# A change to a kernel

A Trainium2 kernel in raw Bass. Each change is traced through the code before it is run; then its result is given, and at the end why.

## The inputs

From the reference program:

~~~python
D_MODEL = 1024
BATCH = 1
SEQ = 256
DEPTH = 1
CHUNK = 64
Q_BLOCK = 128
N_MEM = 256
EPS = 1e-6
SB_HD = 128
SB_HEADS = D_MODEL // SB_HD
SB_W = SB_HEADS * SB_HD
ML_HEADS = 4
ML_HD = D_MODEL // ML_HEADS
ML_W = ML_HEADS * ML_HD
X_HEADS = 4
X_HD = D_MODEL // X_HEADS
X_W = X_HEADS * X_HD
CONV_W = 4
D_FF = 4 * D_MODEL
N_BRANCH = 3
IN_SIZES = (SB_W, SB_W, SB_W, ML_W, ML_W, ML_W, ML_W, ML_HEADS, ML_HEADS, X_W, N_BRANCH * D_MODEL)
IN_SPLITS = tuple(int(v) for v in np.cumsum(IN_SIZES)[:-1])
N_IN = int(sum(IN_SIZES))
HEAD_DIM = 64
N_ATT_HEADS = 12
ATT_WIDTH = N_ATT_HEADS * HEAD_DIM
DILATED_PATTERNS = ((128, 1), (512, 4), (2048, 16))
ATT_BLOCK = 128
SSM_EXPAND = 2
SSM_INNER = SSM_EXPAND * D_MODEL
SSM_HEAD_DIM = 64
SSM_HEADS = SSM_INNER // SSM_HEAD_DIM
SSM_GROUPS = 8
SSM_STATE = 128
SSM_CONV = 4
SSM_CHUNK = 128
CONV_DIM = SSM_INNER + 2 * SSM_GROUPS * SSM_STATE
FFN_HIDDEN = 4 * D_MODEL
N_BRANCHES = 2
IN_PROJ_WIDTH = sum(IN_SPLITS_2)
def setup_inputs(seed=0):
    out = dict(first_inputs(seed))
    for name, value in second_inputs(seed + 1).items():
        if name != "x":
            out[name + "_2"] = value
    return out
def setup_inputs(seed=0):
    import zlib
    import numpy as np
    out = dict(_drawn_inputs(seed))
    spreads = {}
    factors = {'g_mix': 3.634,
     'b_gate': 8.0,
     'conv_b': 64.0,
     'ml_norm_g': 40.872,
     'g_mem': 8.0,
     'q_norm_g': 8.0,
     'k_norm_g': 8.0,
     'g_mlp': 8.453,
     'b_gate_2': 200.0,
     'conv_b_2': 200.0,
     'norm_mix_pre_w_2': 8.0,
     'dt_bias_2': 3.97,
     'd_skip_2': 64.0,
     'ssm_norm_w_2': 64.0,
     'norm_mix_post_w_2': 64.0,
     'norm_ffn_pre_w_2': 64.0,
     'norm_ffn_post_w_2': 64.0,
     'a_log_2': 3.349}
    for name, (base, spread) in spreads.items():
        noise = np.random.default_rng([zlib.crc32(name.encode()), seed]).standard_normal(out[name].shape)
        drawn = base * np.exp(spread * noise) if base else spread * noise
        out[name] = jnp.asarray(drawn.astype(out[name].dtype))
    for name, factor in factors.items():
        out[name] = (out[name] * factor).astype(out[name].dtype)
    return out
~~~

## The kernel

This version passes the check below. Parts that the changes do not touch are left out, as marked.

~~~python
import concourse.bass as bass
from concourse import mybir
from contextlib import ExitStack
FP32 = mybir.dt.float32
FP32R = mybir.dt.float32r
ALU = mybir.AluOpType
ACT = mybir.ActivationFunctionType
AXX = mybir.AxisListType.X
P = 128
T = 256
D = 1024
KT = D // P
# ... lines 13 to 22 left out
    before = [sum(filled[v] for v in range(u % SLOTS, u, SLOTS)) for u in range(len(filled))]
# ... lines 24 to 35 left out
H0, M0, Y0 = 0, 8, 16
YSB, YML, YX = Y0, Y0 + 8, Y0 + 16
YAT, YSS = Y0, Y0 + 6
U0 = 8
SQ = 4400
# ... lines 41 to 64 left out
def build(nc, a, out):
    ctx = ExitStack()
    with ctx:
# ... lines 68 to 70 left out
        def S(name):
            if name not in sems:
                sems[name] = ctx.enter_context(nc.semaphore(name))
            return sems[name]
# ... lines 75 to 79 left out
        res = sb("res", [P, KT, T])
        mix = sb("mix", [P, KT, T])
        cst = sb("cst", [P, 3 * P + 2 * 384])
        ident, ones, later = (cst[:, n * P:(n + 1) * P] for n in range(3))
# ... lines 84 to 89 left out
        arena = sb("arena", [P, 7600])
        ps = ctx.enter_context(nc.psum_tensor("ps", [P, 8, 512], FP32))
        col = param_columns()
        def cells(at, *dims):
            n = 1
            for d in dims:
                n *= d
            v = arena[:, at:at + n]
            if len(dims) == 2:
                return v.rearrange("p (a b) -> p a b", a=dims[0])
            if len(dims) == 3:
                return v.rearrange("p (a b c) -> p a b c", a=dims[0], b=dims[1])
            return v
        def bank(b, *dims):
            v = ps[:, b, :]
            if len(dims) == 3:
                return v[:, 0:dims[0] * dims[1] * dims[2]].rearrange("p (a b c) -> p a b c", a=dims[0], b=dims[1])
            if len(dims) == 2:
                return v[:, 0:dims[0] * dims[1]].rearrange("p (a b) -> p a b", a=dims[0])
            return v[:, 0:dims[0]]
# ... lines 110 to 113 left out
        def need(eng, name, n):
            if n > 0:
                eng.wait_ge(S(name), n)
# ... lines 117 to 138 left out
        def split_hi(act, u):
            s, n = u % SLOTS, u // SLOTS
            act.wait_ge(S(f"w_in{s}"), n * 32 + (32 if s else 0))
            need(act, f"unit{s}", n)
# ... lines 143 to 148 left out
        def finished(eng, u):
            eng.wait_ge(S(f"unit{u % SLOTS}"), u // SLOTS + 1)
# ... lines 151 to 156 left out
        def products(pe, u, o, at, tok, nk=KT, out_=None, start=True, stop=True, lo=None):
            s = u % SLOTS
            dst = unit_bank(u)[:, o] if out_ is None else out_
            for k in range(nk):
# ... lines 161 to 163 left out
                for m, (wt, xt) in enumerate(((w_hi, x_hi), (w_hi, x_lo), (w_lo, x_hi))):
# ... lines 165 to 168 left out
                    last = nc.tensor.matmul(dst, l, r, start=start and k == 0 and m == 0,
                                            stop=stop and k == nk - 1 and m == 2)
            return last
        def thin_products(dst, c0, n, at):
            for k in range(KT):
                c = slice(k * 40 + c0, k * 40 + c0 + n)
                for m, (wt, xt) in enumerate(((thin_hi, x_hi), (thin_hi, x_lo), (thin_lo, x_hi))):
                    last = nc.tensor.matmul(dst, wt[:, c], xt[:, at + k, :], start=k == 0 and m == 0,
                                            stop=k == KT - 1 and m == 2)
            return last
        memt = cells(5120, KT, T)
        c_kq, c_v, c_sq, c_r, c_kqn, c_p, c_pT = (cells(0, 4, T), cells(1024, 2, T), cells(1536, 4, T), cells(2560, 2, T),
                                                  cells(3072, 4, T), cells(4096, 2, T), cells(4608, 2, T))
        g_out, g_arow, g_bsum, g_top, g_one = (cells(5120, 2, T)[0:4], *(cells(n, T)[0:4] for n in (5632, 5888, 6144, 6400)))
        g_lf, g_zf, g_zi = (cells(n, T)[0:4] for n in (6656, 6912, 7168))
        s_q, s_k, s_v, s_e, s_p, s_n, s_ls = (cells(0, 2, T), cells(512, 2, T), cells(1024, 2, T), cells(1536, 2, 384),
                                              cells(2304, 2, 384), cells(3072, 2, 384), cells(3840, 2, 384))
        m_qkp, m_cv, m_v, m_o = cells(4608, 4, 260), cells(5648, 4, T), cells(6672, 2, T), cells(0, 2, T)
        m_bc, m_w, m_sc, m_e, m_hm, m_sq, m_r = (cells(512, 2, T), cells(1024, 384), cells(1408, 384), cells(1792, T),
                                                 cells(2048, 2, T), cells(2560, 2, T), cells(3072, T))
        gt = cells(3344, 2, T)
        a_q, a_k, a_v, a_bias, a_p, a_pT = (cells(0, 2, T), cells(512, 2, T), cells(6144, 2, T), cells(1536, 4, 384),
# ... lines 191 to 197 stand in the diff
        def conv_tiles(i):
            return [2 * i, 2 * i + 1, 2 * i + 8, 2 * i + 9]
        def ssm_tiles(i):
            return [2 * i, 2 * i + 1, i + 16, i + 24]
        def U(stage, i, n=0, per=1):
            return BASE[stage] + per * i + n
# ... lines 204 to 208 left out
        def _(sp):
            def quarters(dst, src, name):
                for n in (0, 4):
                    sp.dma_start(dst[:, n:n + 4], src[:, n:n + 4]).then_inc(S(f"{name}{n}"), 16)
            def gated(stage, w, wp, gate):
                for i in range(4):
                    load(sp, U(stage, i, 0, 2), halves(w, 0, i * CW + gate))
                    load(sp, U(stage, i, 1, 2), halves(wp, 0, i * CW))
            def plain(stage, w, n):
                for i in range(n):
                    load(sp, U(stage, i), halves(w, 0, i * CW))
            def deep(stage, w):
                for i in range(16):
                    load(sp, U(stage, i), halves(w, i % 4 * KT, i // 4 * CW))
            quarters(memt, a["mem_t"], "mem_in")
            for i in range(4):
# ... lines 225 to 228 left out
                if i == 0:
                    load(sp, k, mem_k[::-1])
                    quarters(res[:, :, :], a["x_t"], "x_in")
# ... lines 232 to 243 left out
            gated("gx", w_in, a["w_x_proj"][0], GATE + 2 * D)
            gated("gs", w_in, a["w_sb_proj"][0], GATE)
            gated("gm", w_in, a["w_ml_proj"][0], GATE + D)
            plain("out", a["w_out"][0], 4)
            plain("up", a["w_ff1"][0], 16)
            deep("down", a["w_ff2"][0])
# ... lines 250 to 257 left out
            for i in range(4):
                load(sp, U("ga", i, 0, 2), halves(w_in2, 0, i * CW + GATE2))
                load(sp, U("ga", i, 1, 2), halves(a["w_att_proj_2"][0], 0, i * CW, 6))
# ... lines 261 to 264 left out
            plain("out2", a["w_out_2"][0], 4)
            plain("up2", a["w_up_2"][0], 16)
            deep("down2", a["w_down_2"][0])
            sp.wait_ge(S("y_ready"), 4)
            sp.dma_start(out[0].rearrange("(t p) d -> p t d", p=P), cells(0, 2, D)).then_inc(S("y_out"), 16)
            sp.wait_ge(S("y_out"), 16)
        @block.gpsimd
        def _(pool):
            nc.gpsimd.memset(eps, EPS).then_inc(S("eps"), 1)
            nc.gpsimd.memset(ones, 1.0).then_inc(S("ones"), 1)
# ... lines 275 to 278 left out
            for j in range(4):
                need(pool, "m_hm", j)
                pool.dma_start(m_bc, a["rows"][0:2, j:j + 1, :].rearrange("r h t -> (r h) t").partition_broadcast(P))\
                    .then_inc(S("m_bc"), 16)
            pool.wait_ge(S("dt_rows"), 1)
            pool.dma_start(a["rows"][2], t_acs).then_inc(S("dt_out"), 16)
            pool.wait_ge(S("dt_out"), 16)
# ... lines 286 to 292 stand in the diff
        @block.scalar
        def _(act):
            ahead = iter(range(len(FILLED)))
            chain = Chain(act, S("act_chain"))
            A = nc.scalar.activation
            def inv_rms(dst, src, n):
                chain(A(dst, src, ACT.Ln, bias=eps, scale=1.0 / n))
                return A(dst, dst, ACT.Exp, scale=-0.5)
            def tables():
                act.preload_act_table_set("natural_log_exp_and_others")
            def evac(u, dst, func=ACT.Copy):
                finished(act, u)
                A(dst, unit_bank(u), func).then_inc(taken(u), 1)
            def split():
                split_hi(act, next(ahead))
# ... lines 308 to 325 left out
            for b in range(4):
                v = slice(2 * b, 2 * b + 2)
                act.wait_ge(S(f"x_in{b // 2 * 4}"), 16)
                A(mix[:, v], res[:, v], ACT.Square).then_inc(S("x_sq"), 1)
            split()
            act.wait_ge(S("x_ss"), 1)
            inv_rms(cells(4096, T), bank(7, T), D).then_inc(S("x_rs"), 1)
            split()
            for b in range(4):
                act.wait_ge(S("x_n"), b + 1)
                A(rows(x_hi, H0 + 2 * b, 2), mix[:, 2 * b:2 * b + 2], ACT.Copy).then_inc(S("x_hi"), 1)
# ... lines 337 to 354 left out
            def cross(i, j):
                k, q, _ = cross_units(j)
                evacuated(act, k)
                evacuated(act, q)
                A(c_sq, c_kq, ACT.Square).then_inc(S("c_sq"), 1)
# ... lines 360 to 465 left out
            def mixed(i, n):
                act.wait_ge(S("p_used"), n + 2)
                A(rows(x_hi, 2 * i + M0, 2), rows(mix, 2 * i, 2), ACT.Copy).then_inc(S("mix_hi"), 1)
            def gated(stage, i, k, n, b_gate="b_gate"):
                split()
                gate(U(stage, i, 0, 2), 2 * i + k, n, b_gate)
                split()
# ... lines 473 to 488 left out
            def squares(src, at):
                A(rows(cells(SQ, KT, T), at, 2), rows(src, at, 2), ACT.Square).then_inc(S("n_sq"), 1)
# ... lines 491 to 505 left out
            def hidden(stage, c0):
                for c in range(16):
# ... lines 508 to 513 left out
                    A(rows(x_hi, 2 * c + U0, 2), cells(1024 + 512 * (c % 2), 2, T), ACT.Copy).then_inc(S("f_hi"), 1)
            def deep(dst, done0, stop):
                for b in range(16):
                    if b < stop:
                        split()
                    if b % 4 == 3:
                        act.wait_ge(S(f"deep{b // 4 % 2}"), b // 8 + done0 + 2)
                        squares(dst, b // 4 * 2)
            hidden("up", 0)
            deep(res, 0, 16)
            inverse(1)
            for b in range(4):
                act.wait_ge(S("n_t"), b + 1)
                high(cells(2048, KT, T), "norm_mix_pre_w_2", b)
            A(neg_a, a_log, ACT.Exp).then_inc(S("dt_a"), 1)
            A(thin_hi, tab[:, 0:40 * KT], ACT.Copy).then_inc(S("thin_hi"), 1)
            def step_sizes():
                act.wait_ge(S("dt_b"), 1)
                chain(A(t_sp, t_z, ACT.Abs))
                chain(A(t_sp, t_sp, ACT.Exp, scale=-1.0))
# ... lines 534 to 541 left out
            def att_turned(j):
                act.wait_ge(S("a_t"), j + 1)
                A(a_pT, ps[:, 3:7, 0:384], ACT.Copy).then_inc(S("a_pt"), 1)
            def att_out(j):
                act.wait_ge(S("a_y"), j + 1)
                A(rows(x_hi, 2 * j + YAT, 2), bank(7, 2, T), ACT.Copy).then_inc(S("a_hi"), 1)
# ... lines 548 to 560 left out
            def ssm_tap(i):
                evacuated(act, U("ssm", i, 0, 3))
                evacuated(act, U("ssm", i, 1, 3))
                need(act, "d_L", i)
                first_tap(d_xp, d_cv, "_2", ssm_tiles(i)).then_inc(S("d_c0"), 1)
# ... lines 566 to 574 stand in the diff
                                 bias=acs[:, s, 4 * j + h:4 * j + h + 1], scale=-1.0)
                last.then_inc(S("d_d"), 1)
            def ssm_decay(j):
                act.wait_ge(S("d_d"), j + 1)
                A(d_ec, d_ec, ACT.Exp, scale=-1.0).then_inc(S("d_e"), 1)
            def ssm_square(j):
                act.wait_ge(S("d_y"), j + 1)
                A(d_sq, d_y, ACT.Square).then_inc(S("d_sq"), 1)
            def ssm_norm(j):
                act.wait_ge(S("d_ss"), j + 1)
                inv_rms(d_r, bank(6, T), T).then_inc(S("d_r"), 1)
            def ssm_out(j):
                act.wait_ge(S("d_yn"), j + 1)
                A(rows(x_hi, 2 * j + YSS, 2), d_y, ACT.Copy).then_inc(S("d_hi"), 1)
            att_exps(2)
            split()
            act.wait_ge(S("m_pad"), 2)
# ... lines 592 to 601 stand in the diff
            split()
# ... lines 603 to 617 stand in the diff
            gated("ga", 1, 0, 13, "b_gate_2")
            ssm_square(7)
            gated("ga", 2, 0, 14, "b_gate_2")
            tables()
            ssm_norm(7)
            ssm_out(7)
            gated("ga", 3, 0, 15, "b_gate_2")
            for i in range(4):
                gate(U("gq", i, 0, 3), 2 * i + 8, 16 + i, "b_gate_2")
                for _ in range(3):
# ... lines 628 to 630 left out
            for b in range(4):
                if b < 3:
                    split()
                evacuated(act, U("out2", b))
                squares(mix, 2 * b)
            inverse(2)
            for b in range(4):
                act.wait_ge(S("r_post"), b + 1)
                high(res, "norm_ffn_pre_w_2", b)
                squares(res, 2 * b)
# ... lines 641 to 643 left out
            deep(mix, 2, 14)
            inverse(4)
            for b in range(2):
                act.wait_ge(S("end_t"), 2 * b + 2)
                A(cells(0, 2, D)[:, 1, 512 * b:512 * b + 512], bank(5 + b, 512), ACT.Copy).then_inc(S("y_ready"), 1)
        @block.vector
        def _(dve):
            ahead = iter(range(len(FILLED)))
            chain = Chain(dve, S("dve_chain"))
            V = nc.vector
            tt, ts, stt = V.tensor_tensor, V.tensor_scalar, V.scalar_tensor_tensor
            def split():
                split_lo(dve, next(ahead))
            def evac(u, dst):
                finished(dve, u)
                V.tensor_copy(dst, unit_bank(u)).then_inc(taken(u), 1)
# ... lines 660 to 662 left out
            def low(at, src, hi_name, n, lo_name, k=2):
                dve.wait_ge(S(hi_name), n)
                tt(rows(x_lo, at, k), src, rows(x_hi, at, k).bitcast(FP32), ALU.subtract).then_inc(S(lo_name), 1)
            for n, name in enumerate(("p_used", "q_proj", "deep0", "deep1")):
                V.memset(small[:, 200 + n:201 + n], 0.0).then_inc(S(name), 1)
            for b in range(4):
                v = slice(2 * b, 2 * b + 2)
                dve.wait_ge(S(f"mem_in{b // 2 * 4}"), 16)
                tt(cells(2048, KT, T)[:, v], memt[:, v], memt[:, v], ALU.mult).then_inc(S("mem_sq"), 1)
# ... lines 672 to 678 left out
            for n in (0, 4):
                dve.wait_ge(S("w_hi0_half" if n == 0 else "w_hi0"), 1)
                tt(w_lo[:, 0, n:n + 4], raw[:, 0, n:n + 4], w_hi[:, 0, n:n + 4].bitcast(FP32), ALU.subtract)\
                    .then_inc(S("w_lo0_half" if n == 0 else "w_split0"), 1)
            next(ahead)
            for b in range(4):
                dve.wait_ge(S("x_sq"), b + 1)
                tt(mix[:, 2 * b], mix[:, 2 * b], mix[:, 2 * b + 1], ALU.add).then_inc(S("x_pair"), 1)
            def cross_k(i):
# ... lines 688 to 691 left out
                tt(c_kq[:, 0:2], unit_bank(u), bc(mem_row, 2), ALU.mult).then_inc(taken(u), 1)
# ... lines 693 to 697 left out
            for b in range(4):
                for k in (2 * b, 2 * b + 1):
                    last = stt(mix[:, k], res[:, k], pc("g_mix", k), cells(4096, T), ALU.mult, ALU.mult)
                last.then_inc(S("x_n"), 1)
            split()
            for b in range(4):
                low(H0 + 2 * b, mix[:, 2 * b:2 * b + 2], "x_hi", b + 1, "x_lo")
            dve.wait_ge(S("tab"), 16)
            dve.wait_ge(S("thin_hi"), 1)
            tt(thin_lo, tab[:, 0:40 * KT], thin_hi.bitcast(FP32), ALU.subtract).then_inc(S("thin_lo"), 1)
# ... lines 708 to 710 left out
            def gate_inputs():
                dve.wait_ge(S("g_z"), 1)
                ts(g_zi, bank(7, 2, T)[0:4, 0], b_i, None, ALU.add)
                ts(g_zf, bank(7, 2, T)[0:4, 1], b_f, None, ALU.add).then_inc(S("g_b"), 1)
                dve.wait_ge(S("g_b"), 1)
            def gate_rows():
                chain(V.memset(g_one, 1.0))
                dve.wait_ge(S("g_sp"), 1)
                chain(stt(g_lf, g_zf, 0.0, g_lf, ALU.min, ALU.subtract))
                chain(V.tensor_tensor_scan(g_bsum, g_one, g_lf, 0.0, ALU.mult, ALU.add))
                chain(tt(g_arow, g_zi, g_bsum, ALU.subtract))
                chain(V.tensor_tensor_scan(g_top, g_arow, g_arow, 0.0, ALU.max, ALU.max))
# ... lines 723 to 728 stand in the diff
                    g = pc(("k_norm_g", "q_norm_g")[n // 2], n % 2)
                    last = stt(c_kqn[:, n], c_kq[:, n], g, c_r[:, n // 2], ALU.mult, ALU.mult)
                last.then_inc(S("c_n"), 1)
                dve.wait_ge(S("c_n"), j + 1)
                if i < 4:
# ... lines 734 to 739 left out
                chain(V.tensor_reduce(cx[:, 4:6], bank(4, 2, T), AXX, ALU.max, negate=True))
# ... lines 741 to 744 left out
                chain(V.reciprocal(cx[:, 6:8], cx[:, 2:4]))
# ... lines 746 to 762 left out
            def stick_rest(j):
                z = ps[:, 3:5, 0:384]
                dve.wait_ge(S("s_abs"), j + 1)
                chain(ts(s_n, z, P ** -0.5, 0.0, ALU.mult, ALU.max))
                dve.wait_ge(S("s_sp"), j + 1)
                chain(tt(s_n, s_n, s_p, ALU.add))
                chain(stt(s_ls, z, P ** -0.5, s_n, ALU.mult, ALU.subtract))
                tt(diagonals(s_n, 2), diagonals(s_n, 2), bc(diagonals(strict3, 1), 2), ALU.mult).then_inc(S("s_nm"), 1)
            def stick_later(j):
                dve.wait_ge(S("s_lt"), j + 1)
                tt(s_ls, s_ls, ps[:, 5:7, 0:384], ALU.subtract).then_inc(S("s_la"), 1)
                dve.wait_ge(S("s_A"), j + 1)
                tt(diagonals(s_p, 2), diagonals(s_p, 2), bc(diagonals(strict3, 1), 2), ALU.mult).then_inc(S("s_Am"), 1)
# ... lines 776 to 784 left out
            def conv(pad, dst, name, tiles, stride):
                for m in range(1, 4):
                    if m > 1:
                        chain(last)
                    for n in range(4):
                        last = stt(dst[:, n], pad[:, n, m:m + T], pc("conv_w" + name, tiles[n] + stride * m),
                                   dst[:, n], ALU.mult, ALU.add)
# ... lines 792 to 795 left out
            def mlstm_weights(j):
                dve.wait_ge(S("m_bc"), 16 * j + 16)
                for s, (lo, hi, at) in enumerate(((0, T, 0), (P, T, T))):
                    last = ts(m_w[:, at:at + hi - lo], m_bc[:, 0, lo:hi], acol[:, s, j:j + 1], 0.0, ALU.add, ALU.min)
                last.then_inc(S("m_w0"), 1)
                dve.wait_ge(S("m_w"), j + 1)
                chain(tt(diagonals(m_w, 1), diagonals(m_w, 1), diagonals(incl3, 1), ALU.mult))
# ... lines 803 to 805 left out
            def mlstm_divide(j):
                dve.wait_ge(S("m_den"), j + 1)
                dve.wait_ge(S("m_e"), j + 1)
                chain(stt(m_r, bank(4, T), -1.0, m_e, ALU.mult, ALU.max))
                chain(tt(m_r, m_r, bank(4, T), ALU.max))
                chain(V.reciprocal(m_r, m_r))
                dve.wait_ge(S("m_num"), j + 1)
                tt(m_hm, bank(5, 2, T), bc(m_r, 2), ALU.mult).then_inc(S("m_hm"), 1)
            def mlstm_scale(j):
# ... lines 815 to 817 left out
                chain(last)
            def mlstm_gate(j):
                dve.wait_ge(S("m_o"), j + 1)
                tt(m_hm, m_hm, m_o, ALU.mult).then_inc(S("m_y"), 1)
# ... lines 822 to 833 left out
            for i in range(1, 4):
# ... lines 835 to 838 left out
                split()
                split()
                mlstm_divide(i - 1)
                mlstm_conv(i)
# ... lines 843 to 851 stand in the diff
                finished(dve, u)
                tt(gt, gt, unit_bank(u), ALU.mult).then_inc(taken(u), 1)
                evacuated(dve, u)
                if first:
                    V.tensor_copy(dst, gt).then_inc(S("p_used"), 1)
                else:
                    tt(dst, dst, gt, ALU.add).then_inc(S("p_used"), 1)
                if n is not None:
                    low(2 * i + M0, dst, "mix_hi", n, "mix_lo")
            mlstm_weights(3)
            gated("gx", 0, True)
            mlstm_scores(3)
            gated("gx", 1, True)
            mlstm_divide(3)
            gated("gx", 2, True)
            mlstm_scale(3)
            mlstm_gate(3)
            gated("gx", 3, True)
            for i in range(4):
                gated("gs", i, False)
            for i in range(4):
                gated("gm", i, False, i + 1)
            def lower(src, g, b, splits):
                for k in (2 * b, 2 * b + 1):
# ... lines 876 to 882 stand in the diff
                        split()
                    finished(dve, u)
                    d = dst[:, 2 * b:2 * b + 2]
                    last = tt(d, d, unit_bank(u), ALU.add) if add else V.tensor_copy(d, unit_bank(u))
# ... lines 887 to 892 stand in the diff
                v = slice(2 * b, 2 * b + 2)
                tt(cells(2048, KT, T)[:, v], src[:, v], bc(rs_row(), 2), ALU.mult).then_inc(S("n_t"), 1)
            def added(g, b, before):
                dve.wait_ge(S("n_t"), before + b + 1)
# ... lines 897 to 903 stand in the diff
                    u = U(stage, c)
                    f, q = cells(512 * (c % 2), 2, T), cells(1024 + 512 * (c % 2), 2, T)
                    evacuated(dve, u)
                    chain(tt(q, f, bc(rs_row(), 2), ALU.mult))
# ... lines 908 to 914 stand in the diff
                    if b % 4 == 3:
                        c = b // 4
                        finished(dve, U(stage, b))
# ... lines 918 to 926 stand in the diff
                if b < 3:
                    scaled(1, res, b + 1)
                lower(nt, "norm_mix_pre_w_2", b, 1)
            chain(V.memset(t_one, 1.0))
            dve.wait_ge(S("dt_a"), 1)
            chain(ts(neg_a, neg_a, -1.0, None, ALU.mult))
            dve.wait_ge(S("thin_hi"), 2)
            tt(thin_lo, tab[:, 0:40 * KT], thin_hi.bitcast(FP32), ALU.subtract).then_inc(S("thin_lo"), 1)
            def step_sizes():
                dve.wait_ge(S("dt_z"), 1)
                ts(t_z, bank(4, T)[0:32], dtb, None, ALU.add).then_inc(S("dt_b"), 1)
                dve.wait_ge(S("dt_b"), 1)
                dve.wait_ge(S("dt_sp"), 1)
                chain(stt(t_dt, t_z, 0.0, t_sp, ALU.max, ALU.add))
                chain(ts(t_la, t_dt, neg_a, None, ALU.mult))
                V.tensor_tensor_scan(t_acs, t_one, t_la, 0.0, ALU.mult, ALU.add).then_inc(S("dt_rows"), 1)
# ... lines 943 to 946 left out
            def att_logits(j):
                dve.wait_ge(S("a_bias"), 16 * j + 16)
                dve.wait_ge(S("a_l"), j + 1)
                stt(a_p, ps[:, 3:7, 0:384], 0.125, a_bias, ALU.mult, ALU.add).then_inc(S("a_b"), 1)
# ... lines 951 to 953 left out
            def att_weights(j):
                dve.wait_ge(S("a_p"), j + 1)
                chain(V.reciprocal(ax[:, 16:24], ax[:, 8:16]))
                for t, v in enumerate((slice(0, P), slice(P, 384))):
                    r = bc(ax[:, 16 + 4 * t:20 + 4 * t], v.stop - v.start, 2)
                    last = tt(a_p[:, :, v], a_p[:, :, v], r, ALU.mult)
                last.then_inc(S("a_pn"), 1)
            def att_low(j):
                low(2 * j + YAT, bank(7, 2, T), "a_hi", j + 1, "a_lo")
# ... lines 963 to 978 left out
            def ssm_inputs(j):
                dve.wait_ge(S("d_cb"), j + 1)
                tt(d_cb, bank(3, 384), incl3, ALU.mult)
                for t in range(2):
# ... lines 983 to 989 stand in the diff
                need(dve, "d_lo", j)
                for c in range(2):
                    last = ts(d_y[:, c], d_cv[:, c], skip[:, 2 * j + c:2 * j + c + 1], None, ALU.mult)
                last.then_inc(S("d_s"), 1)
            def ssm_gate(j):
                dve.wait_ge(S("d_yp"), j + 1)
                dve.wait_ge(S("d_s"), j + 1)
                chain(tt(d_y, d_y, bank(5, 2, T), ALU.add))
                evacuated(dve, U("ssm", j, 2, 3))
                tt(d_y, d_y, d_z, ALU.mult).then_inc(S("d_y"), 1)
            def ssm_conv(i):
                dve.wait_ge(S("d_c0"), i + 1)
                conv(d_xp, d_cv, "_2", ssm_tiles(i), 32).then_inc(S("d_cv"), 1)
            def ssm_scale(j):
                dve.wait_ge(S("d_r"), j + 1)
                for c in range(2):
                    last = stt(d_y[:, c], d_y[:, c], pc("ssm_norm_w_2", 2 * j + c), d_r, ALU.mult, ALU.mult)
                last.then_inc(S("d_yn"), 1)
            def ssm_low(j):
                low(2 * j + YSS, d_y, "d_hi", j + 1, "d_lo")
            att_logits(2)
            split()
            V.memset(d_xp[:, :, 0:3], 0.0).then_inc(S("m_pad"), 1)
# ... lines 1013 to 1038 stand in the diff
            ssm_scale(7)
            ssm_low(7)
            gated("ga", 3, True)
            for i in range(4):
                for _ in range(3):
                    split()
                evacuated(dve, U("gq", i, 0, 3))
                finished(dve, U("gq", i, 2, 3))
                tt(gt, gt, ps[:, 3:5, 0:T], ALU.mult).then_inc(S("q_proj"), 1)
                dve.wait_ge(S("q_proj"), i + 2)
# ... lines 1049 to 1055 stand in the diff
                    scaled(2, mix, b + 1)
# ... lines 1057 to 1067 stand in the diff
                    scaled(4, mix, b + 1)
                added("norm_ffn_post_w_2", b, 8).then_inc(S("end"), 1)
            for b in range(2):
                dve.wait_ge(S("end_t"), 2 * b + 1)
                V.tensor_copy(cells(0, 2, D)[:, 0, 512 * b:512 * b + 512], bank(3 + b, 512)).then_inc(S("y_ready"), 1)
        @block.tensor
        def _(pe):
            FP, TOK = False, True
            def mm(o, l, r, start=True, stop=True):
                return nc.tensor.matmul(o, l, r, start=start, stop=stop)
            def tr(o, i):
                return nc.tensor.transpose(o, i, ident[0:i.shape[0], 0:i.shape[0]])
            def begin(u):
                need(pe, f"bank{u % SLOTS}", BANKED[u])
                pe.wait_ge(S(f"w_split{u % SLOTS}"), u // SLOTS + 1)
            def half(u, o, at, tok=FP, nk=KT, lo=None):
                if o == 0:
                    begin(u)
                last = products(pe, u, o, at, tok, nk, lo=lo)
                if o == 1:
                    last.then_inc(S(f"unit{u % SLOTS}"), 1)
            def unit(u, at, tok=FP, nk=KT, lo=None):
                half(u, 0, at, tok, nk, lo)
                half(u, 1, at, tok, nk)
            def first_unit():
                for o in range(2):
                    dst = unit_bank(0)[:, o]
                    cols = slice(o * P, (o + 1) * P)
                    for k in range(KT):
                        pe.wait_ge(S("mem_hi"), k // 2 + 1)
                        pe.wait_ge(S("w_hi0" if k // 4 else "w_hi0_half"), 1)
                        nc.tensor.matmul(dst, w_hi[:, 0, k, cols], x_hi[:, M0 + k, :], start=k == 0, stop=False)
                    for k in range(KT):
                        pe.wait_ge(S("mem_lo"), k // 2 + 1)
                        nc.tensor.matmul(dst, w_hi[:, 0, k, cols], x_lo[:, M0 + k, :], start=False, stop=False)
                    for k in range(KT):
                        pe.wait_ge(S("w_split0" if k // 4 else "w_lo0_half"), 1)
                        last = nc.tensor.matmul(dst, w_lo[:, 0, k, cols], x_hi[:, M0 + k, :],
                                                start=False, stop=k == KT - 1)
                last.then_inc(S("unit0"), 1)
            pe.wait_ge(S("ones"), 1)
            for b in range(4):
                pe.wait_ge(S("mem_sq"), b + 1)
                for k in (2 * b, 2 * b + 1):
                    last = mm(bank(6, T), ones, cells(2048, KT, T)[:, k], k == 0, k == KT - 1)
            last.then_inc(S("mem_ss"), 1)
            first_unit()
            for b in range(4):
                pe.wait_ge(S("x_pair"), b + 1)
                last = mm(bank(7, T), ones, mix[:, 2 * b], b == 0, b == 3)
# ... lines 1118 to 1127 left out
                    last = thin_products(bank(7, 2, T)[0:4, part], 4 * part, 4, H0)
                last.then_inc(S("g_z"), 1)
            def gate_columns():
                pe.wait_ge(S("g_rows"), 1)
                for t in range(2):
# ... lines 1133 to 1141 stand in the diff
                for t in range(2):
                    for d in range(2):
                        last = mm(bank(4, 2, T)[:, t], c_kqn[:, 2 + d, t * P:(t + 1) * P], c_kqn[:, d], d == 0, d == 1)
                last.then_inc(S("c_lg"), 1)
            def cross_turn(j):
# ... lines 1147 to 1151 left out
            def cross_values(j):
                pe.wait_ge(S("c_pt"), j + 1)
                evacuated(pe, cross_units(j)[2])
                for d in range(2):
                    for m in range(2):
                        last = mm(bank(6, 2, T)[:, d], c_v[:, m, d * P:(d + 1) * P], c_pT[:, m], m == 0, m == 1)
                last.then_inc(S("c_y"), 1)
            _, q, v = cross_units(0)
            unit(v, M0, TOK)
            unit(q, H0, FP, lo=("x_lo", 0, 2))
            for i in range(1, 5):
                k, q, v = (U("cross", i, n, 3) for n in range(3))
                mem = M0 if i < 4 else H0
                half(k, 0, mem)
# ... lines 1166 to 1168 left out
                half(k, 1, mem)
                half(q, 0, H0)
                cross_logits(i - 1)
                half(q, 1, H0)
                half(v, 0, mem, TOK)
                cross_turn(i - 1)
                half(v, 1, mem, TOK)
# ... lines 1176 to 1178 left out
            def stick_logits(j):
                evacuated(pe, U("stick", j, 0, 3))
                evacuated(pe, U("stick", j, 1, 3))
                for h in range(2):
                    mm(bank(3 + h, 384)[:, 0:T], s_k[:, h, 0:P], s_q[:, h, :])
                    last = mm(bank(3 + h, 384)[:, T:384], s_k[:, h, P:T], s_q[:, h, P:T])
                last.then_inc(S("s_z"), 1)
            def stick_sums(j):
                pe.wait_ge(S("s_nm"), j + 1)
                for h in range(2):
                    mm(bank(5 + h, 384)[:, 0:T], later, s_n[:, h, 0:T], True, False)
                    mm(bank(5 + h, 384)[:, P:T], ones, s_n[:, h, T:384], False, True)
                    last = mm(bank(5 + h, 384)[:, T:384], later, s_n[:, h, T:384])
# ... lines 1192 to 1208 left out
            def mlstm_scores(j):
# ... lines 1210 to 1212 left out
                for d in range(2):
                    last = mm(bank(3, 384)[:, T:384], m_cv[:, 2 + d, P:T], m_cv[:, d, P:T], d == 0, d == 1)
                last.then_inc(S("m_s"), 1)
            def mlstm_values(j):
                pe.wait_ge(S("m_sc"), j + 1)
                evacuated(pe, U("mlstm", j, 2, 4))
                mm(bank(4, T), ones, m_sc[:, 0:T], True, False)
                mm(bank(4, T)[:, P:T], ones, m_sc[:, T:384], False, True).then_inc(S("m_den"), 1)
                for d in range(2):
                    mm(bank(5, 2, T)[:, d], m_v[:, 0, d * P:(d + 1) * P], m_sc[:, 0:T], True, False)
                    last = mm(bank(5, 2, T)[:, d, P:T], m_v[:, 1, d * P:(d + 1) * P], m_sc[:, T:384], False, True)
                last.then_inc(S("m_num"), 1)
            def mlstm_sums(j):
                pe.wait_ge(S("m_sq"), j + 1)
                for d in range(2):
                    last = mm(bank(6, T), ones, m_sq[:, d], d == 0, d == 1)
                last.then_inc(S("m_ss"), 1)
            q, k, v, o = (U("mlstm", 0, n, 4) for n in range(4))
            half(q, 0, H0)
            stick_logits(3)
            half(q, 1, H0)
            unit(k, H0)
            stick_sums(3)
            unit(v, H0, TOK)
            stick_values(3)
            unit(o, H0)
            for i in range(1, 4):
                q, k, v, o = (U("mlstm", i, n, 4) for n in range(4))
                unit(q, H0)
                mlstm_scores(i - 1)
                unit(k, H0)
                half(v, 0, H0, TOK)
                mlstm_values(i - 1)
                half(v, 1, H0, TOK)
                half(o, 0, H0)
                mlstm_sums(i - 1)
                half(o, 1, H0)
            def gated(stage, i, at, nk=KT):
                unit(U(stage, i, 0, 2), H0)
                unit(U(stage, i, 1, 2), at, FP, nk)
            pe.wait_ge(S("c_lo"), 4)
            gated("gx", 0, YX)
            mlstm_scores(3)
            gated("gx", 1, YX)
            mlstm_values(3)
            gated("gx", 2, YX)
            mlstm_sums(3)
            gated("gx", 3, YX)
            pe.wait_ge(S("s_lo"), 4)
            for i in range(4):
                gated("gs", i, YSB)
            pe.wait_ge(S("m_lo"), 4)
# ... lines 1265 to 1273 stand in the diff
                for b in range(16):
                    u, c = U(stage, b), b // 4
                    begin(u)
                    pe.wait_ge(S("f_lo"), 8 * done0 + 4 * (b % 4 + 1))
                    if b % 4 == 0:
                        pe.wait_ge(S(f"deep{c % 2}"), c // 2 + done0 + 1)
                    for o in range(2):
                        last = products(pe, u, o, U0 + KT * (b % 4), FP, out_=bank(3 + c % 2 * 2 + o, T),
                                        start=b % 4 == 0, stop=b % 4 == 3)
                    last.then_inc(S(f"unit{u % SLOTS}"), 1)
            unit(U("out", 0), M0, lo=("mix_lo", 0, 2))
            unit(U("out", 1), M0)
            norm(0, 0)
            unit(U("out", 2), M0)
            norm(0, 1)
            unit(U("out", 3), M0)
            half(U("up", 0), 0, H0, lo=("n_lo", 0, 1))
            norm(0, 2)
            half(U("up", 0), 1, H0)
            norm(0, 3)
            for i in range(1, 16):
                unit(U("up", i), H0)
            deep("down", 0)
# ... lines 1297 to 1309 left out
            def att_logits(j):
# ... lines 1311 to 1314 left out
                for h in range(4):
                    o, c = head(h)
                    mm(bank(3 + h, 384)[:, 0:P], a_q[o, c, 0:P], a_k[o, c, 0:P])
                    last = mm(bank(3 + h, 384)[:, P:384], a_q[o, c, P:T], a_k[o, c, :])
                last.then_inc(S("a_l"), 1)
            def att_turn(j):
# ... lines 1321 to 1324 left out
                last.then_inc(S("a_t"), 1)
            def att_values(j):
                pe.wait_ge(S("a_pt"), j + 1)
                evacuated(pe, U("att", j, 2, 3))
                for h in range(4):
                    o, c = head(h)
                    mm(bank(7, 2, T)[o, c], a_v[:, 0, 64 * h:64 * h + 64], a_pT[:, h, 0:T], True, False)
                    last = mm(bank(7, 2, T)[o, c, P:T], a_v[:, 1, 64 * h:64 * h + 64], a_pT[:, h, T:384], False, True)
                last.then_inc(S("a_y"), 1)
            q, k, v = (U("att", 0, n, 3) for n in range(3))
            unit(q, H0, lo=("n_lo", KT, 1))
            step_sizes()
            unit(k, H0)
            half(v, 0, H0, TOK)
            step_columns()
            half(v, 1, H0, TOK)
            for i in (1, 2):
                q, k, v = (U("att", i, n, 3) for n in range(3))
                att_logits(i - 1)
                unit(q, H0)
                unit(k, H0)
                half(v, 0, H0, TOK)
                att_turn(i - 1)
                half(v, 1, H0, TOK)
                att_values(i - 1)
            def ssm_scores(j):
                pe.wait_ge(S("d_xc"), j + 1)
                mm(bank(3, 384)[:, 0:T], d_cv[:, 2, 0:P], d_cv[:, 3, :])
                mm(bank(3, 384)[:, T:384], d_cv[:, 2, P:T], d_cv[:, 3, P:T])
# ... lines 1354 to 1356 left out
                last.then_inc(S("d_cb"), 1)
            def ssm_values(j):
                pe.wait_ge(S("d_L"), j + 1)
                for h in range(4):
                    o, c = head(h)
                    mm(bank(5, 2, T)[o, c], d_xd[:, 0, 64 * h:64 * h + 64], d_ec[:, h, 0:T], True, False)
                    last = mm(bank(5, 2, T)[o, c, P:T], d_xd[:, 1, 64 * h:64 * h + 64], d_ec[:, h, T:384], False, True)
                last.then_inc(S("d_yp"), 1)
            def ssm_sums(j):
                pe.wait_ge(S("d_sq"), j + 1)
                for c in range(2):
                    last = mm(bank(6, T), ones, d_sq[:, c], c == 0, c == 1)
                last.then_inc(S("d_ss"), 1)
            x, b_c, z = (U("ssm", 0, n, 3) for n in range(3))
            att_logits(2)
            unit(x, H0)
            unit(b_c, H0)
            half(z, 0, H0)
            att_turn(2)
            half(z, 1, H0)
            att_values(2)
            for i in range(1, 8):
# ... lines 1379 to 1391 stand in the diff
            ssm_sums(7)
            gated("ga", 3, YAT, 6)
            pe.wait_ge(S("d_lo"), 8)
            for i in range(4):
                unit(U("gq", i, 0, 3), H0)
                pe.wait_ge(S("q_proj"), i + 1)
                for kb in range(2):
                    u = U("gq", i, 1 + kb, 3)
                    begin(u)
                    for o in range(2):
                        last = products(pe, u, o, YSS + KT * kb, FP, out_=bank(3 + o, T), start=kb == 0, stop=kb == 1)
                    last.then_inc(S(f"unit{u % SLOTS}"), 1)
            unit(U("out2", 0), M0, lo=("mix_lo", 4, 2))
            for b in range(1, 4):
                unit(U("out2", b), M0)
                norm(2, b - 1)
            norm(2, 3)
            half(U("up2", 0), 0, H0, lo=("n_lo", 2 * KT, 1))
            for b in range(2):
                norm(3, b)
            half(U("up2", 0), 1, H0)
            for b in range(2, 4):
                norm(3, b)
            for i in range(1, 16):
                unit(U("up2", i), H0)
            deep("down2", 2)
            for b in range(4):
                norm(4, b)
            for b in range(2):
                pe.wait_ge(S("end"), 2 * b + 2)
                for t in range(2):
                    for k in range(4):
                        last = tr(bank(3 + 2 * t + b, 4, P)[:, k], res[:, 4 * b + k, t * P:(t + 1) * P])
                    last.then_inc(S("end_t"), 1)
INPUTS = ("x", "mem", "g_mix", "w_in", "b_if", "b_gate", "conv_w", "conv_b", "ml_norm_g", "g_mem", "w_mem_kv",
          "q_norm_g", "k_norm_g", "w_sb_proj", "w_ml_proj", "w_x_proj", "w_out", "g_mlp", "w_ff1", "w_ff2",
# ... lines 1428 to 1430 left out
def constants():
    import numpy as np
    p, f = np.arange(P)[:, None], np.arange(P)[None, :]
    one = np.ones((P, P))
    table = np.concatenate([p == f, one, p > f, f > p, one, f > p, f >= p, one, f >= p], 1)
    first = [2.0 ** (-(i + 1)) for i in range(8)]
    slopes = np.array(first + [2.0 ** (-0.5 * (i + 1)) for i in range(0, 8, 2)], np.float32)
# ... lines 1438 to 1483 left out
~~~

## The check

Each version is built for the chip and then run in the instruction-level simulator with its race detector on. The run must end, and the outputs must be finite and agree with the reference within bounds. A version can fail by a data race, a semaphore race, a deadlock, NaN or inf, wrong values, a read of memory that it has not written, or a refusal by the build. The simulator fills memory that was never written with NaN and refuses most reads of bytes that still belong to an earlier tile.

## Change 1, to the kernel above

~~~diff
--- before.py
+++ after.py
@@ -191,7 +191,7 @@
                                             cells(3072, 4, 384), cells(4608, 4, 384))
         t_acs, t_dt, t_z, t_la, t_sp, t_one = (mix[0:32, n] for n in range(6))
         d_xp, d_cv, d_z = cells(0, 4, 260), cells(1040, 4, T), cells(2064, 2, T)
-        d_ab, d_cb, d_xd, d_ec, d_sq, d_r, d_y = (cells(3600, 4, T), cells(4624, 384), cells(5008, 2, T), cells(5520, 4, 384),
+        d_ab, d_cb, d_xd, d_ec, d_sq, d_r, d_y = (cells(3584, 4, T), cells(4624, 384), cells(5008, 2, T), cells(5520, 4, 384),
                                                   cells(2576, 2, T), cells(3088, T), cells(7056, 2, T))
         def rs_row():
             return cells(4096, T)
@@ -286,7 +286,7 @@
             for j in range(3):
                 need(pool, "a_b", j)
                 pool.dma_start(a_bias, a["att_bias"][:, 4 * j:4 * j + 4, :]).then_inc(S("a_bias"), 16)
-            pool.wait_ge(S("a_lo"), 3)
+            pool.wait_ge(S("a_t"), 3)
             for j in range(8):
                 need(pool, "d_d", j)
                 pool.dma_start(d_ab, a["rows"][2, 4 * j:4 * j + 4, :].partition_broadcast(P)).then_inc(S("d_bc"), 16)
@@ -566,9 +566,11 @@
             def ssm_silu(i):
                 act.wait_ge(S("d_cv"), i + 1)
                 A(d_cv, d_cv, ACT.Silu).then_inc(S("d_xc"), 1)
+            def ssm_z(i):
                 evac(U("ssm", i, 2, 3), d_z, ACT.Silu)
             def ssm_exponents(j):
                 act.wait_ge(S("d_bc"), 16 * j + 16)
+                need(act, "d_yp", j)
                 for h in range(4):
                     for s, (lo, hi, at) in enumerate(((0, T, 0), (P, T, T))):
                         last = A(d_ec[:, h, at:at + hi - lo], d_ab[:, h, lo:hi], ACT.Relu,
@@ -592,10 +594,11 @@
             evac(U("ssm", 0, 0, 3), d_xp[:, 0:2, 3:259])
             split()
             att_turned(2)
-            split()
             ssm_tap(0)
+            split()
             att_out(2)
             ssm_silu(0)
+            ssm_z(0)
             ssm_exponents(0)
             tables()
             ssm_decay(0)
@@ -603,15 +606,16 @@
             for i in range(1, 8):
                 evac(U("ssm", i, 0, 3), d_xp[:, 0:2, 3:259])
                 split()
-                split()
                 ssm_tap(i)
-                ssm_square(i - 1)
+                split()
                 ssm_exponents(i)
                 ssm_silu(i)
+                ssm_z(i)
+                ssm_square(i - 1)
                 tables()
+                ssm_decay(i)
+                split()
                 ssm_norm(i - 1)
-                ssm_decay(i)
-                split()
                 ssm_out(i - 1)
             gate(U("ga", 0, 0, 2), 0, 12, "b_gate_2")
             split()
@@ -723,6 +727,8 @@
                 ts(g_out[:, 0], g_top, -1.0, None, ALU.mult)
                 stt(g_out[:, 1], g_bsum, -1.0, g_top, ALU.mult, ALU.subtract).then_inc(S("g_rows"), 1)
             def cross(i, j):
+                dve.wait_ge(S("c_sq"), j + 1)
+                tt(c_sq[:, 0:4:2], c_sq[:, 0:4:2], c_sq[:, 1:4:2], ALU.add).then_inc(S("c_pair"), 1)
                 split()
                 dve.wait_ge(S("c_r"), j + 1)
                 for n in range(4):
@@ -843,9 +849,9 @@
                 mlstm_scale(i - 1)
                 split()
                 mlstm_gate(i - 1)
-            def gated(stage, i, first, n=None):
-                split()
-                split()
+            def gated(stage, i, first, n=None, splits=2):
+                for _ in range(splits):
+                    split()
                 u = U(stage, i, 1, 2)
                 dst = rows(mix, 2 * i, 2)
                 evacuated(dve, u - 1)
@@ -876,7 +882,11 @@
                     dve.wait_ge(S("n_hi"), KT * splits + k + 1)
                     stt(x_lo[:, H0 + k], src[:, k], pc(g, k), x_hi[:, H0 + k].bitcast(FP32),
                         ALU.mult, ALU.subtract).then_inc(S("n_lo"), 1)
-            def four(stage, dst, add, g=None):
+            def pair(n, b):
+                sq = cells(SQ, KT, T)
+                dve.wait_ge(S("n_sq"), 4 * n + b + 1)
+                tt(sq[:, 2 * b], sq[:, 2 * b], sq[:, 2 * b + 1], ALU.add).then_inc(S("n_pair"), 1)
+            def four(stage, dst, add, n, g=None):
                 for b in range(4):
                     u = U(stage, b)
                     if b < 3:
@@ -887,6 +897,7 @@
                     last.then_inc(taken(u), 1)
                     if g is not None:
                         lower(dst, g, b, 0)
+                    pair(n, b)
             def scaled(n, src, b):
                 if b == 0:
                     dve.wait_ge(S("n_r"), n + 1)
@@ -897,7 +908,7 @@
                 for k in (2 * b, 2 * b + 1):
                     last = stt(res[:, k], cells(2048, KT, T)[:, k], pc(g, k), res[:, k], ALU.mult, ALU.add)
                 return last
-            four("out", res, True, "g_mlp")
+            four("out", res, True, 0, "g_mlp")
             split()
             def hidden(stage, c0):
                 for c in range(16):
@@ -908,7 +919,7 @@
                     tt(q, q, f, ALU.mult).then_inc(S("f_sq"), 1)
                     split()
                     low(2 * c + U0, q, "f_hi", c + c0 + 1, "f_lo")
-            def deep(stage, dst, add, stop):
+            def deep(stage, dst, add, n, stop):
                 for b in range(16):
                     if b < stop:
                         split()
@@ -918,9 +929,10 @@
                         d, v = rows(dst, 2 * c, 2), ps[:, 3 + c % 2 * 2:5 + c % 2 * 2, 0:T]
                         last = tt(d, d, v, ALU.add) if add else V.tensor_copy(d, v)
                         last.then_inc(S(f"deep{c % 2}"), 1)
+                        pair(n, c)
             dve.wait_ge(S("n_r"), 1)
             hidden("up", 0)
-            deep("down", res, True, 16)
+            deep("down", res, True, 1, 16)
             nt = cells(2048, KT, T)
             scaled(1, res, 0)
             for b in range(4):
@@ -983,7 +995,9 @@
                     last = tt(d_xd[:, t].rearrange("p (h c) -> p h c", h=4),
                               bank(4, 2, T)[:, t].rearrange("p (h c) -> p h c", h=4),
                               bc(dtc[:, t, 4 * j:4 * j + 4], 64, 2), ALU.mult)
-                chain(last)
+                last.then_inc(S("d_in"), 1)
+            def ssm_mask(j):
+                dve.wait_ge(S("d_in"), j + 1)
                 dve.wait_ge(S("d_e"), j + 1)
                 tt(d_ec, d_ec, bc(d_cb, 4), ALU.mult).then_inc(S("d_L"), 1)
             def ssm_skip(j):
@@ -1013,26 +1027,30 @@
             att_weights(2)
             split()
             evac(U("ssm", 0, 1, 3), d_xp[:, 2:4, 3:259])
+            ssm_conv(0)
             split()
             att_low(2)
-            ssm_conv(0)
             for i in range(1, 8):
                 ssm_inputs(i - 1)
+                ssm_mask(i - 1)
                 split()
                 if i > 1:
                     ssm_scale(i - 2)
                     ssm_low(i - 2)
                 ssm_skip(i - 1)
-                split()
                 evac(U("ssm", i, 1, 3), d_xp[:, 2:4, 3:259])
+                split()
+                ssm_conv(i)
+                split()
                 ssm_gate(i - 1)
-                ssm_conv(i)
-                split()
+            ssm_inputs(7)
+            ssm_mask(7)
+            split()
             ssm_scale(6)
             ssm_low(6)
-            gated("ga", 0, True)
-            ssm_inputs(7)
             ssm_skip(7)
+            split()
+            gated("ga", 0, True, splits=0)
             gated("ga", 1, True)
             ssm_gate(7)
             gated("ga", 2, True)
@@ -1049,7 +1067,7 @@
                 dst = rows(mix, 2 * i, 2)
                 tt(dst, dst, gt, ALU.add).then_inc(S("p_used"), 1)
                 low(2 * i + M0, dst, "mix_hi", i + 5, "mix_lo")
-            four("out2", mix, False)
+            four("out2", mix, False, 2)
             scaled(2, mix, 0)
             for b in range(4):
                 if b < 3:
@@ -1057,11 +1075,13 @@
                 added("norm_mix_post_w_2", b, 4).then_inc(S("r_post"), 1)
                 if b > 0:
                     lower(res, "norm_ffn_pre_w_2", b - 1, 2)
+                    pair(3, b - 1)
             lower(res, "norm_ffn_pre_w_2", 3, 2)
+            pair(3, 3)
             split()
             dve.wait_ge(S("n_r"), 4)
             hidden("up2", 16)
-            deep("down2", mix, False, 14)
+            deep("down2", mix, False, 4, 14)
             scaled(4, mix, 0)
             for b in range(4):
                 if b < 3:
@@ -1133,9 +1153,9 @@
                     last = tr(bank(7, 2, 4)[:, t], g_arow[:, t * P:(t + 1) * P])
                 last.then_inc(S("g_ct"), 1)
             def cross_sums(j):
-                pe.wait_ge(S("c_sq"), j + 1)
-                for n in range(4):
-                    last = mm(bank(3, 2, T)[:, n // 2], ones, c_sq[:, n], n % 2 == 0, n % 2 == 1)
+                pe.wait_ge(S("c_pair"), j + 1)
+                for n in range(2):
+                    last = mm(bank(3, 2, T)[:, n], ones, c_sq[:, 2 * n])
                 last.then_inc(S("c_ss"), 1)
             def cross_logits(j):
                 pe.wait_ge(S("c_n"), j + 1)
@@ -1265,9 +1285,8 @@
             for i in range(4):
                 gated("gm", i, YML)
             def norm(n, b):
-                pe.wait_ge(S("n_sq"), 4 * n + b + 1)
-                for k in (2 * b, 2 * b + 1):
-                    last = mm(bank(7, T), ones, cells(SQ, KT, T)[:, k], k == 0, k == KT - 1)
+                pe.wait_ge(S("n_pair"), 4 * n + b + 1)
+                last = mm(bank(7, T), ones, cells(SQ, KT, T)[:, 2 * b], b == 0, b == 3)
                 if b == 3:
                     last.then_inc(S("n_ss"), 1)
             def deep(stage, done0):
@@ -1379,13 +1398,19 @@
                 x, b_c, z = (U("ssm", i, n, 3) for n in range(3))
                 unit(x, H0)
                 ssm_scores(i - 1)
-                unit(b_c, H0)
+                half(b_c, 0, H0)
+                if i > 1:
+                    ssm_sums(i - 2)
+                half(b_c, 1, H0)
                 ssm_values(i - 1)
                 unit(z, H0)
-                ssm_sums(i - 1)
             pe.wait_ge(S("a_lo"), 3)
-            gated("ga", 0, YAT, 6)
+            x, b_c = (U("ga", 0, n, 2) for n in range(2))
+            unit(x, H0)
             ssm_scores(7)
+            half(b_c, 0, YAT, FP, 6)
+            ssm_sums(6)
+            half(b_c, 1, YAT, FP, 6)
             gated("ga", 1, YAT, 6)
             ssm_values(7)
             gated("ga", 2, YAT, 6)
~~~

### Trace

1. Hunks in diff order.
 - `d_ab` moves from arena 3600 to 3584.
 - Pool's gate for it becomes `a_t` ≥ 3 instead of `a_lo` ≥ 3.
 - Scalar: `ssm_z` is cut out of `ssm_silu`, and `ssm_exponents` gains `need(act, "d_yp", j)`.
 - Scalar's prologue and the order of the seven ssm loop trips change (`split`, `ssm_z`, `ssm_square`, `ssm_norm`, `ssm_decay`).
 - Vector `cross`: a pair add on `c_sq`, new semaphore `c_pair`.
 - `gated` takes `splits`.
 - New `pair`, semaphore `n_pair`, called in `four`, `deep` and beside `lower`.
 - Vector: `ssm_inputs` splits into inputs (`d_in`) and `ssm_mask`; its ssm loop and tail are reordered.
 - Tensor: `cross_sums` and `norm` use the pair sums; `ssm_sums` moves one trip later, between halves of `b_c`.

2. Does the new `d_ab` hit live bytes? It covers 3584..4608. `a_p` is 3072..4608 and `a_pT` 4608..6144. The last reader of `a_p` is `att_turn(2)`, whose last transpose raises `a_t` to 3. The end at 4608 leaves `a_pT` alone, so `pool.wait_ge(S("a_t"), 3)` suffices. `gt` (3344..3856) overlaps it, but the first ga gate follows `ssm_exponents(7)` on Scalar, with the wait `d_d` ≥ 8 in `ssm_decay(7)` between them.

3. Prologue. `d_cv` (1040..2064) overlaps `a_bias` (1536..3072). `ssm_tap(0)` comes after `att_exps(2)` and after the evacuation of unit (0,1), which Vector performs after `att_logits(2)`. `d_ec` (5520..7056) overlaps `a_pT` and `a_v`; `att_out(2)`, waiting `a_y` ≥ 3, still precedes `ssm_exponents(0)`. Both are closed.

4. Cross pairs. `c_sq[:, 0:4:2]` selects 0 and 2, and `1:4:2` selects 1 and 3; the old sums were n // 2, so (0,1) and (2,3) agree. The add waits `c_sq` ≥ j+1, and PE waits `c_pair` ≥ j+1. Both SBUF operands are on 128 partitions. Two single matmuls write columns 0..255 and 256..511 of bank 3; by the Trainium skill's PSUM page a starting matmul clears bits, not data, so the first result survives the second. The body of Scalar's `cross` and part of `cross_k` are left out, so slot progress there cannot be fully traced.

5. Norm pairs. `n_sq` reaches 4n+b+1 after each block; `pair(n, b)` sums into row 2b and PE reads that row, with start at b == 0 and stop at b == 3. The calls use n = 0 (out), 1 (down), 2 (out2), 3 (ffn pre) and 4 (down2), four each, so n_pair ends at 20. In `four`, Scalar squares block b after `evacuated`, which Vector has already signalled before `pair`; there is no cycle.

6. Split counts. Counting back from out2, Vector starts ssm trip i with splits done through (i,1), and Scalar with splits through (i,2). Vector's three splits per trip remain. After trip 7 the two extra splits replace those of `gated("ga", 0, True, splits=0)`. Scalar also keeps three per trip. The totals match.

7. Deadlock in trip i? PE's `ssm_sums(i-2)` needs Scalar `ssm_square(i-2)`, placed in Scalar trip i-1 before `ssm_norm(i-2)`. The first half of `b_c` needs Vector split (i,1), placed before `ssm_gate(i-2)`. Vector `ssm_mask(i-1)` needs `ssm_decay(i-1)`, which precedes `ssm_norm(i-2)`. Scalar split (i,2) also precedes `ssm_norm(i-2)`, so Vector gets through `ssm_mask(i-1)` and that split to `ssm_scale(i-2)`. No circle is found. In the tail, `ssm_sums(6)` lies between the ga 0 halves and `ssm_norm(6)` waits for it, with all needed splits done.

8. `d_ec` reuse: `ssm_exponents(i)` overwrites what `ssm_values(i-1)` reads. Its former guard was `ssm_square(i-1)`; now `need(act, "d_yp", i)` covers exactly that read. `d_cv` reuse: `ssm_tap(i)` has `d_L` ≥ i for PE's reads, and the evacuation of (i,1), issued by Vector after `ssm_skip(i-1)`, for the skip read.

9. `d_z` (2064..2576) is a single buffer. Does its writer still follow its old reader? The reader is `tt(d_y, d_y, d_z, ALU.mult).then_inc(S("d_y"), 1)` in `ssm_gate(i-1)`. The writer is `evac(U("ssm", i, 2, 3), d_z, ACT.Silu)`. Before the change, Scalar ran `ssm_square(i-1)`, waiting `d_y` ≥ i, before `ssm_silu(i)` that held this evac. Now the order is `ssm_silu(i)`, `ssm_z(i)`, `ssm_square(i-1)`, so the `d_y` wait comes after the write.

10. Trip i = 1 by hand, looking for another edge.
 - Scalar's waits before `ssm_z(1)`: the evacuations of (1,0) and (1,1), `d_L` ≥ 1, splits (2,0) and (2,1), `d_bc` ≥ 32, `d_yp` ≥ 1, `d_cv` ≥ 2, and unit (1,2) finished.
 - Vector's trip 1: inputs(0), mask(0), split (1,2), skip(0), evac (1,1), split (2,0), conv(1), split (2,1), then `ssm_gate(0)`.
 - `d_cv` ≥ 2 comes from conv(1), which lies before gate(0). `d_yp` ≥ 1 comes from PE.
 - Unit (1,2) needs Vector split (1,2), also before gate(0), and a bank freed by Scalar's own `ssm_z(0)`.
 None of these waits implies that gate(0) has read `d_z`. The `evacuated` wait inside gate orders gate after z(0) only, not before z(1).

11. Middle trip i = 4 gives the same pair, z(4) against gate(3). The last, i = 7, gives z(7) against gate(6). `ssm_gate(7)` has no later writer of `d_z`.

12. Remaining buffers. `d_sq` is rewritten by square(i-1) after norm(i-2), which waited `d_ss`; fine. `d_y` is rewritten by skip(i-1) after `need(dve, "d_lo", i-1)`; fine. Banks 3 and 4 are rewritten by scores(i-1) after `d_xc` ≥ i, which follows conv(i-1) and so inputs(i-2).

13. Weighing: the only established fault is the unordered write of `d_z` by Scalar against Vector's read in `ssm_gate(i-1)`. It is absent of ordering in every trip from i = 1, so the race detector should report it before any value comparison. Wrong gate values would follow on an unlucky schedule, and are secondary. The forecast is a data race on arena cells 2064..2576.

Verdict before the run: it fails with a data race (chance of passing: 4 in 100).

### Result

The version failed with a data race.

~~~text
RaceCondition: Single-core race (core 0)
READ(arena) without proper synchronization with prior op WRITE(arena) which is Activation instruction #419, but this READ is only synchronized with Activation instructions through #409.
Prior Instruction I-1557 : ACT Activation wait:S[unit0]>=39 out=[dt.float32@arena_set+2064:[[7600, 128], [1, 512]]] in=[dt.float32@ps_set:[[4096, 128], [1, 512]], 0, 1, 0] func=ActivationFunctionType.Silu  update:S[bank0]++1
Current Instruction I-3167 : DVE TensorTensor wait:S[bank0]>=32 out=[dt.float32@arena_set+7056:[[7600, 128], [1, 512]]] in=[dt.float32@arena_set+7056:[[7600, 128], [1, 512]], dt.float32@arena_set+2064:[[7600, 128], [1, 512]]] op=AluOpType.mult  update:S[d_y]++1
~~~

## Trying a fix

Steps 9 and 10 found this: Activation #419, I-1557, is the Silu evacuation into `d_z` at arena 2064; the Vector multiply I-3167, into `d_y` at 7056, is the previous trip's gate, synchronized only through Activation #409. `ssm_z` lacks a `d_y` wait.

~~~diff
--- before.py
+++ after.py
@@ -568,4 +568,5 @@
                 A(d_cv, d_cv, ACT.Silu).then_inc(S("d_xc"), 1)
             def ssm_z(i):
+                need(act, "d_y", i)
                 evac(U("ssm", i, 2, 3), d_z, ACT.Silu)
             def ssm_exponents(j):
~~~

`d_y` reaches i only after `ssm_gate(i-1)` has read `d_z`, so every overwrite is ordered. A cycle is the new risk. Before that gate Vector needs `ssm_conv(i)`, its splits and `ssm_values(i-1)`; Scalar's matching tap, splits and exponent wait all precede `ssm_z(i)`, so none appears. Trip 0 adds no wait. Left-out helpers and a later fault hidden by the first remain the doubt. Chance of passing: 88 in 100.

The patched version passed the check.

The pass bears out that `need(act, "d_y", i)` orders the write after the gate's read without a cycle; it was not run on a chip, and no hunk is proven alone. This cures the fault. It gives up the overlap of the Silu evacuation with the gate. In the loop, `ssm_square(i - 1)` then repeats a wait already met. A second `d_z` buffer could keep the overlap, but the printed ssm layout leaves no free run of 512 cells in `arena` for it.

## Why change 1 failed

A single buffer that one engine reads and another refills may be refilled only when its last read is ordered before the write, by a wait for the reader's increment or for a later event that implies it. Before the change, `ssm_square` supplied that wait for `d_z` incidentally, by standing ahead of the evacuation on Scalar's queue. A chip would be exposed as well: the Trainium skill's architecture page says that engines run in parallel and synchronize only through semaphores, so the gate may multiply by the next trip's values. Whether it does is timing.

The trace in hindsight. The forecast was right. Step 9 decided it, with step 10 showing that none of the listed waits implies the read of `d_z`. Trip 1 in step 10 is the first exposed trip, and the message's counts fit it: with three slots and the units counted in the order of the calls, `S[unit0]>=39` is unit 114, the `z` unit of ssm trip 1. `SLOTS` and `BASE` are left out, so this is inferred. Steps 4, 6 and 7 rest partly on left-out lines (Scalar's `cross` and the split helpers). The patched version keeps the other hunks, so the check accepted the `c_pair`, `n_pair`, `d_ab` and `d_ec` changes and the tail order together.

To carry over. When an evacuation into a single buffer is moved on its queue, check that a wait on the last reader's increment, or one that implies that read, still stands before it, even where that wait belonged to a neighbouring helper with another purpose.
